# A change to a kernel

A Trainium2 kernel in raw Bass. Each change is traced through the code before it is run; then its result is given, and at the end why.

## The inputs

From the reference program:

~~~python
D_MODEL = 1024
BATCH = 1
SEQ = 1024
DEPTH = 1
HEAD_DIM = 64
Q_BLOCK = 128
EPS = 1e-6
A_HEADS = 8
A_W = A_HEADS * HEAD_DIM
B_HEADS = 8
B_W = B_HEADS * HEAD_DIM
B_Q_RANK = 256
B_KV_RANK = 128
IDX_HEADS = 8
IDX_DIM = 32
IDX_TOPK_MAX = 256
C_GROUPS = ((128, 1), (512, 4), (2048, 16))
C_HEADS_PER_GROUP = 4
C_HEADS = C_HEADS_PER_GROUP * len(C_GROUPS)
C_W = C_HEADS * HEAD_DIM
IN_WIDTHS = (A_W, A_W, A_W, A_HEADS, A_W,
             B_Q_RANK, B_KV_RANK, IDX_DIM, IDX_HEADS, B_W,
             C_W, C_W, C_W, C_W,
             D_MODEL, D_MODEL, D_MODEL)
D_IN = sum(IN_WIDTHS)
kernel_name = "hybrid_fox_dsa_dilated_gated"
F32 = jnp.float32
_drawn_inputs = setup_inputs
def setup_inputs(seed: int = 0) -> dict:
    key = jax.random.key(seed)
    ks = jax.random.split(key, 16)
    nrm = lambda k, shape, fan_in: jax.random.normal(k, shape, F32) * (fan_in ** -0.5)
    return {
        "x": jax.random.normal(ks[0], (BATCH, SEQ, D_MODEL), F32),
        "norm_g": 1.0 + 0.05 * jax.random.normal(ks[1], (DEPTH, D_MODEL), F32),
        "w_in": nrm(ks[2], (DEPTH, D_MODEL, D_IN), D_MODEL),
        "b_forget": 1.0 + 0.5 * jax.random.normal(ks[3], (DEPTH, A_HEADS), F32),
        "g_cq": 1.0 + 0.05 * jax.random.normal(ks[4], (DEPTH, B_Q_RANK), F32),
        "w_uq": nrm(ks[5], (DEPTH, B_Q_RANK, B_W), B_Q_RANK),
        "w_uq_idx": nrm(ks[6], (DEPTH, B_Q_RANK, IDX_HEADS * IDX_DIM), B_Q_RANK),
        "g_ckv": 1.0 + 0.05 * jax.random.normal(ks[7], (DEPTH, B_KV_RANK), F32),
        "w_ukv": nrm(ks[8], (DEPTH, B_KV_RANK, 2 * HEAD_DIM), B_KV_RANK),
        "w_a": nrm(ks[9], (DEPTH, A_W, D_MODEL), A_W),
        "w_b": nrm(ks[10], (DEPTH, B_W, D_MODEL), B_W),
        "w_c": nrm(ks[11], (DEPTH, C_W, D_MODEL), C_W),
        "w_o": nrm(ks[12], (DEPTH, D_MODEL, D_MODEL), D_MODEL),
        "final_g": 1.0 + 0.05 * jax.random.normal(ks[13], (D_MODEL,), F32),
    }
def setup_inputs(seed=0):
    import zlib
    import numpy as np
    out = dict(_drawn_inputs(seed))
    spreads = {}
    factors = {'g_ckv': 6.884}
    for name, (base, spread) in spreads.items():
        noise = np.random.default_rng([zlib.crc32(name.encode()), seed]).standard_normal(out[name].shape)
        drawn = base * np.exp(spread * noise) if base else spread * noise
        out[name] = __import__('jax').numpy.asarray(drawn.astype(out[name].dtype))
    for name, factor in factors.items():
        out[name] = (out[name] * factor).astype(out[name].dtype)
    return out
~~~

## The kernel

This version passes the check below. Parts that the changes do not touch are left out, as marked.

~~~python
from contextlib import ExitStack
import numpy as np
import concourse.bass as bass
from concourse import mybir
P = 128
D = 1024
T = 1024
KC = D // P
TB = T // P
HALF = 512
HD = 64
A_HEADS, B_HEADS, C_HEADS, IDX_HEADS = 8, 8, 12, 8
IDX_DIM = 32
TOPK = 256
PICKS = 6
BY_ACT = (4, 5)
EPS = 1e-6
SCALE = HD ** -0.5
C_GROUPS = ((128, 1), (512, 4), (2048, 16))
NEG = -1e30
CAUSAL = -1e38
WIDTHS = (("qa", 512), ("ka", 512), ("va", 512), ("fa", 8), ("za", 512), ("cq", 256), ("ckv", 128), ("kidx", 32),
          ("widx", 8), ("zb", 512), ("qc", 768), ("kc", 768), ("vc", 768), ("zc", 768), ("ga", D), ("gb", D), ("gc", D))
COL, at = {}, 0
# ... lines 25 to 29 left out
ALU = mybir.AluOpType
ACTF = mybir.ActivationFunctionType
RAW = 3
SPL = 3
EARLY = 1
RATE_B = 0.84
PTS = 4
RELUS = 3
IDX_BLOCKS = ((7,), (6,), (5,), (4,), (3, 2))
LOW = 32
ROWS = P
PW = 432
NCH = {"a": 4, "b": 4, "c": 6}
def c_slope(h):
    return float(np.float32(2.0 ** (-8.0 * (h + 1) / C_HEADS)))
def build_plan():
    plan, uses, blocks = [], [0] * 4, []
    count = {"ring": 0, "tp": 0, "hs": 0, "S": 0, "L": 0, "unit": 0, "z": 0, "zt": 0, "qk": 0}
    tiles, unit_of_tp, units_seen, last_split = {}, [], [], {}
    def use(b):
        uses[b] += 1
        return b, uses[b] - 1
    def ring():
        count["ring"] += 1
        return use(2 + count["ring"] % 2)
    def nxt(name, n=1):
        count[name] += n
        return count[name] - n
    def step(kind, **kw):
        plan.append((kind, kw))
        return kw
    later, defer = [], [False]
    def flush_later():
        while later:
            later.pop(0)()
    soon = []
    def flush_soon():
        while soon:
            soon.pop(0)()
    def split(br, c):
        for t in range(2):
            z = step("z_split", c=c, th=t, zn=count["z"] - 2 + t, hs=nxt("hs"), br=br)
            last_split[br, t] = z["hs"]
    def multiply(br, c, th):
        share = ring()
        step("share", br=br, c=c, th=th, u=share)
        step("z_product", br=br, c=c, th=th, zn=nxt("z"), share=share, held=last_split.get((br, th)))
    def shared(br, c):
        for th in range(2):
            share = ring()
            step("share", br=br, c=c, th=th, u=share)
            step("z_shared", br=br, c=c, th=th, zn=nxt("z"), share=share, held=last_split.get((br, th)))
        split(br, c)
    def tile_pieces(kind, c, src, chunks=KC, parts=1, **kw):
        u = [use(0), use(1)]
        tiles[kind, c] = u
# ... lines 86 to 117 left out
    def tile(*args, **kw):
        for _ in tile_pieces(*args, **kw):
            pass
    fill, owed = [], [0.0]
    def pump(pieces):
        waiting = len(soon)
        owed[0] += pieces
        while owed[0] >= 1 and fill:
            owed[0] -= 1
            flush_later()
            try:
                next(fill[0])
            except StopIteration:
                fill.pop(0)
                owed[0] += 1
                continue
            while waiting and soon:
                waiting -= 1
                soon.pop(0)()
        while waiting and soon:
            waiting -= 1
            soon.pop(0)()
        if not fill:
            owed[0] = 0.0
    def flush():
        while fill:
            pump(1)
        flush_later()
        flush_soon()
    picking = [("bit", n) for n in range(32)] + [("bound", 0), ("above", 0), ("above", 1), ("count", 0), ("equal", 0), ("equal", 1)]
    picking += [(kind, i) for i in range(2, TB) for kind in ("ties", "mask")]
    def pick():
        if picking:
            kind, n = picking.pop(0)
            step(kind, n=n)
# ... lines 153 to 158 left out
            def logits():
                x = units[s]
                x["slots"] = 2 if x["W"] > HALF else 1
                x.update(S=nxt("S", x["slots"]), L=nxt("L", 2), unit=nxt("unit"))
                units_seen.append(x)
                plan.append(("logits", x))
            def turn(x, groups):
                for g in x["groups"][groups]:
                    g.update(use=ring(), tp=nxt("tp"))
                    unit_of_tp.append(x)
                step("turn", unit=x, groups=groups)
# ... lines 170 to 209 left out
    def attend(br, after):
        units, before = [], {}
        for ch in range(NCH[br]):
            def next_fill(ch=ch):
                if br != "c" or ch:
                    flush()
                    fill.extend(qkv(br, ch + 1) if ch + 1 < NCH[br] else after())
            def v_turns(ch=ch):
                for half in range(2):
                    tiles["V" + br, ch, half] = ring()
                    step("v_turn", br=br, ch=ch, half=half, use=tiles["V" + br, ch, half])
            at = len(units)
            before.setdefault(at, []).append(next_fill)
            if br == "c" and ch == 0:
                before.setdefault(2, []).append(lambda: step("gates"))
                before.setdefault(4, []).append(lambda: step("gate_sums", u=[ring(), ring()]))
                before.setdefault(6, []).append(lambda: step("gate_split"))
            before.setdefault(at + 1, []).append(v_turns)
            if br == "a":
                for i in range(4):
                    def bcast(h=2 * ch + i % 2, th=i // 2):
                        tiles["negc", h, th] = ring()
                        step("c_bcast", h=h, th=th, u=tiles["negc", h, th])
                    before.setdefault(at - 5 + i if ch else (0, 0, 2, 3)[i], []).append(bcast)
            for b in range(TB):
                W = {0: P * min(b + 1, 2), 1: P * (b % 2 + 1), 2: P}[ch // 2] if br == "c" else P * (b + 1)
                units.append(dict(br=br, ch=ch, b=b, W=W))
        pair_run(units, before, 0.8)
    def qkv(br, ch, parts=1):
        return [tile_pieces(w + br, ch, "h", parts=parts) for w in "qkv"]
    def share_turns(br):
        for half in range(2):
            step("share_turn", br=br, half=half, use=ring(), hs=nxt("hs"))
# ... lines 243 to 262 left out
    def x_pair(first, kp):
        step("x_turn", parts=[(2 * kp, first, 2), (2 * kp + 1, first, 2)], use=use(kp), hs=nxt("hs"))
    def x_turns(chunks):
        for kc in chunks:
            step("x_turn", parts=[(kc, TB // 2, 4)], use=use(kc % 4), hs=nxt("hs"))
    def turn_back(half, parts, free=None):
        for i, part in enumerate(parts):
            a = step("back", half=half, part=part, use=use(i % 4) if free else ring())
            if part < 3:
                a["hs"] = nxt("hs")
    def tokens(tb, chunks=range(KC)):
        step("tokens", tb=tb, chunks=chunks)
# ... lines 275 to 310 left out
    def project(kind, c, th):
        if kind == "b_q":
            step(kind, c=c, th=th, u=ring())
        else:
            step(kind, c=c, th=th, u=ring(), hs=nxt("hs"))
            low[kind, c] = count["hs"]
    pump(2)
    for th in range(2):
# ... lines 319 to 326 left out
        def end():
            if h in (1, 2):
                project("i_q", 1, h - 1)
            pump(1)
# ... lines 331 to 340 left out
        for half in range(2):
# ... lines 342 to 348 left out
    defer[0] = False
    step("phase", name="c_merge")
    flush_later()
    while fill:
        pump(1)
        a = next(a for kind, a in reversed(plan) if kind == "block")
        b = blocks[a["n"]]
        if a["th"] == 0 and (b["kind"] == "gc" or b["base"] == 0 and (b["kind"] == "wc" or b["c"] in (2, 4))):
            pick()
    flush()
    assert not picking
# ... lines 360 to 374 left out
    for half in range(2):
# ... lines 376 to 379 left out
def hybrid_layer_kernel(nc, x, norm_g, w_in, b_forget, g_cq, w_uq, w_uq_idx, g_ckv, w_ukv, w_a, w_b, w_c, w_o, final_g,
                        out):
    plan, blocks, info = build_plan()
    tiles, units = info["tiles"], info["units"]
    with ExitStack() as ctx:
        def sb(name, shape, dt=F32, es=ctx):
            return es.enter_context(nc.sbuf_tensor(name, shape, dt))
        def psum(name, cols):
            return ctx.enter_context(nc.psum_tensor(name, [P, cols], F32))
        def sem(name):
            return ctx.enter_context(nc.semaphore(name))
        hs = sb("hs", [P, 2, KC, T], F32R)
        w_raw = sb("w_raw", [P, RAW, 4, P])
        w_hl = sb("w_hl", [P, SPL, 2, 4, P], F32R)
        score = sb("score", [P, P * TB * (TB + 1) // 2])
        rowsT = sb("rowsT", [ROWS, T], F32R)
        sel = sb("sel", [ROWS, A_HEADS, HD], F32R)
        ident = sb("ident", [P, P])
        tri_b = sb("tri_b", [P, P], BF16)
# ... lines 399 to 411 left out
        def at(kib, name, shape, dt=F32):
            with ExitStack() as es:
                if kib:
                    sb(name + "_below", [P, int(kib * 256)], F32, es)
                return sb(name, shape, dt, es)
# ... lines 417 to 426 left out
        f_raw, f_cum = at(92, "f_raw", [A_HEADS, T]), at(88, "f_cum", [A_HEADS, T])
# ... lines 428 to 432 left out
        Y = {"c": at(0, "yc", [P, 6, T]), "a": at(0, "ya", [P, 4, T]), "b": at(64, "yb", [P, 4, T])}
        Q = {"c": [at(k, f"qc{k}", [P, T]) for k in (24, 36)],
             "a": [at(k, f"qa{k}", [P, 2, T], F32R) for k in (80, 16)]}
        K = {"c": [at(k, f"kc{k}", [P, T]) for k in (28, 40)],
             "a": [at(k, f"ka{k}", [P, 2, T], F32R) for k in (88, 56)]}
        V = {"c": [at(k, f"vc{k}", [P, TB, P]) for k in (32, 44)], "a": [at(k, f"va{k}", [P, TB, P]) for k in (68, 24)],
             "b": at(96, "vb", [P, TB, HD])}
        VT = {"c": at(48, "vtc", [P, T]), "a": at(72, "vta", [P, T])}
        PR = {"c": at(52, "pc", [P, 2, 2 * P]), "a": at(28, "pa", [P, 2, T]), "b": at(32, "pb", [P, 2, T])}
        PT = {"c": at(54, "ptc", [P, 4, 4, P]), "a": at(36, "pta", [P, 4, 4, P]), "b": at(40, "ptb", [P, 4, 4, P])}
        idle_out, ties = at(96, "idle_out", [P, T], BF16), at(96, "ties", [P, T], F16)
        idle_out8, state = at(71, "idle_out8", [P, 6 * P], U8), at(71.75, "state", [P, 10, PICKS], I32)
        bits, cand, keep, pos, val, thr, over, above, carry, need = (state[:, i, :] for i in range(10))
        pos, val, thr, over, need = (t.bitcast(F32) for t in (pos, val, thr, over, need))
        bmc = at(62, "bmc", [P, 2, 2 * P])
        negc = [at(k, f"negc{k}", [P, T]) for k in (44, 48, 52, 64)]
        khb, qb, srow = at(80, "khb", [P, 2, T], F32R), at(88, "qb", [P, 2, 2, HALF], F32R), at(76, "srow", [P, T])
        statT, natS = at(24, "statT", [8, 3, T]), at(36, "natS", [P, TB, 3, 2, 4])
        eS, wS, shareN = at(37, "eS", [P, 3, TB, 4]), at(38, "wS", [P, 3, TB, 4]), at(39, "shareN", [P, TB, 3, 4])
        mxS = at(40, "mxS", [P, TB, 4])
        shareC, selC = at(64, "shareC", [ROWS, T], F32R), at(68, "selC", [ROWS, C_HEADS, HD], F32R)
        YH = {"c": at(0, "ych", [P, 6, T], F32R), "a": at(0, "yah", [P, 4, T], F32R), "b": at(64, "ybh", [P, 4, T], F32R)}
        YL = {"c": at(24, "ycl", [P, 6, T], F32R), "a": at(16, "yal", [P, 4, T], F32R), "b": at(0, "ybl", [P, 4, T], F32R)}
# ... lines 456 to 462 left out
        bank = [psum(f"bank{i}", HALF) for i in range(4)]
# ... lines 464 to 466 left out
        qb_dram = nc.dram_tensor("qb_scratch", [B_HEADS // 2, P, T], F32, kind="Internal").ap()
        kb_dram = nc.dram_tensor("kb_scratch", [P, 2, T], F32R, kind="Internal").ap()
        vb_dram = nc.dram_tensor("vb_scratch", [P, TB, HD], F32, kind="Internal").ap()
        m_dram = nc.dram_tensor("merged_scratch", [KC, P, T], F32, kind="Internal").ap()
        consts_in, fg_in, xo_in = sem("consts_in"), sem("fg_in"), sem("xo_in")
        x_in = [sem(f"x_in{i}") for i in range(TB)]
        m_stored, m_loaded = [sem(f"m_stored{i}") for i in range(2)], [sem(f"m_loaded{i}") for i in range(2)]
# ... lines 474 to 476 left out
        bank_full = [sem(f"bank_full{i}") for i in range(4)]
        bank_free = [sem(f"bank_free{i}") for i in range(4)]
        slot_full, slot_free, logit_ready = sem("slot_full"), sem("slot_free"), sem("logit_ready")
# ... lines 480 to 486 left out
        forget_sum, forget_log, gates_ready, bias_in = (sem(n) for n in
            ("forget_sum", "forget_log", "gates_ready", "bias_in"))
        cum_ready, kidx_high, kidx_low = sem("cum_ready"), sem("kidx_high"), sem("kidx_low")
        rows_zero, cum_high, cum_low = sem("rows_zero"), sem("cum_high"), sem("cum_low")
        qk_high = sem("qk_high")
        kv_spilled, q_spilled = sem("kv_spilled"), sem("q_spilled")
        relu_used, score_done = sem("relu_used"), sem("score_done")
        cand_ready, act_counted = sem("cand_ready"), sem("act_counted")
        bias_ready, sel_ready = sem("bias_ready"), sem("sel_ready")
# ... lines 496 to 503 left out
        act_chain, dve_chain = sem("act_chain"), sem("dve_chain")
        ended = {e: sem(f"ended_{e}") for e in ("pe", "act", "dve", "pool")}
        def full(eng, u):
            eng.wait_ge(bank_full[u[0]], u[1] + 1)
        def freed(eng, u):
            eng.wait_ge(bank_free[u[0]], u[1] + 1)
        def claim(pe, u):
            if u[1]:
                pe.wait_ge(bank_free[u[0]], u[1])
        def phase_end(eng, name, k):
            if name == "pool":
                eng.sem_inc(ended[name], 1)
            else:
                eng.drain().then_inc(ended[name], 1)
            if name != "pe":
                for other in ended:
                    if other != name:
                        eng.wait_ge(ended[other], k)
        def block_done(eng, n):
            if blocks[n]["last"]:
                full(eng, blocks[n]["done"])
            else:
                eng.wait_ge(w_used, sum(not b["last"] for b in blocks[:n + 1]))
# ... lines 527 to 530 left out
            def cols(w, col, width=P):
                return w[rows, col:col + width].rearrange("(k p) c -> p k c", p=P)
# ... lines 533 to 540 left out
        def v_tokens(br, ch, t, b):
            g = ch // 2 if br == "c" else 0
            if g == 1:
                return t.rearrange("q (x r) -> q r x", r=4)[:, b // 2, (b % 2) * P:(b % 2 + 1) * P]
            return t[:, b * P:(b + 1) * P]
        def score_of(i):
            o = P * i * (i + 1) // 2
            return score[:, o:o + P * (i + 1)]
        def wo_of(half, cc):
            return wo_hl[half][:, (cc + KC // 2) % KC]
        def gate_of(br, c, th):
            if br == "b" and c == KC - 1:
                return last_gate[:, th * HALF:(th + 1) * HALF]
            return tm[:, 2 * (c % 2) + th, :]
        def logit_bias(u, hh):
            if u["br"] == "a":
                return negc[(2 * u["ch"] + hh) % 4][:, 0:u["W"]]
            if u["br"] == "b":
                return score_of(u["b"])
            return bmc[:, hh, 0:P] if u["ch"] // 2 == 2 else bmc[:, hh, 2 * P - u["W"]:2 * P]
        def stats_of(u, hh):
            if u["br"] == "c":
                h4 = 2 * (u["ch"] % 2) + hh
                return stat[:, u["ch"] // 2, u["b"], 0, h4:h4 + 1], stat[:, u["ch"] // 2, u["b"], 1, h4:h4 + 1]
            k, h = (u["L"] + hh) % 8, 2 * u["ch"] + hh
            return nmax[:, k:k + 1], den[:, u["b"], h:h + 1]
        def slot_of(u, hh):
            if u["slots"] == 2:
                return u["S"] + hh, slot[(u["S"] + hh) % 2][:, 0:u["W"]]
            return u["S"], slot[u["S"] % 2][:, hh * HALF:hh * HALF + u["W"]]
        def last_slot(u):
            return u["S"] + u["slots"] - 1
        steps = {}
        for kind, a in plan:
# ... lines 575 to 578 left out
        last_S, last_pv, last_logit = {}, {}, {}
        for u in units:
            last_S[u["br"], u["ch"]] = last_slot(u)
            last_pv[u["br"], u["ch"]] = u["pv"]
            last_logit[u["br"], u["ch"]] = u["L"] + 1
        units_c = [u for u in units if u["br"] == "c"]
        stat_uses = [a["use"] for a in steps["stat_turn"]]
        share_uses = {br: [a["use"] for a in steps["share_turn"] if a["br"] == br] for br in "cab"}
        shares = {"c": shareC, "a": rowsT, "b": rowsT}
        def turned_room(eng, grp):
            if grp["tp"] >= PTS:
                full(eng, info["unit_of_tp"][grp["tp"] - PTS]["pv"])
        def stat_rows(a):
            g, half = a["g"], a["half"]
            y, src = statT[:, g, :], bank[a["use"][0]][0:8, :]
            if g == 0:
                y = y[:, half * HALF:(half + 1) * HALF]
            elif g == 1:
                y = y.rearrange("q (x r) -> q r x", r=4)[:, 2 * half:2 * half + 2, :]
                src = src.rearrange("q (r x) -> q r x", r=2)
            else:
                y = y.rearrange("q (u c) -> q c u", c=16)[:, 8 * half:8 * half + 8, :]
                src = src.rearrange("q (c u) -> q c u", c=8)
            return y, src
# ... lines 603 to 636 left out
        def _(pool):
            g = nc.gpsimd
            chain = [0]
            def then(ins):
                chain[0] += 1
                ins.then_inc(pool_consts, 1)
                pool.wait_ge(pool_consts, chain[0])
# ... lines 644 to 663 left out
            def load_first_sums(branches):
                for c in range(2):
                    pool.wait_ge(m_stored[c], 16 * (KC // 2) * branches)
                    pool.dma_start(ms[:, c, :], m_dram[c]).then_inc(m_loaded[c], 16)
            def load_q(ch, half):
                src = qb_dram[ch][:, half * HALF:(half + 1) * HALF]
                pool.dma_start(qb[:, half, 1, :].bitcast(F32), src).then_inc(qb_in[half], 16)
            k = 0
            for kind, a in plan:
# ... lines 673 to 698 left out
                elif kind == "nat_split":
                    j = a["part"]
                    if j % 2:
                        kk = slice(2 * j, 2 * j + 2)
                        pool.wait_ge(nat_high, j + 1)
                        g.tensor_tensor(pw_hl[:, kk, 1, :], pw_raw[:, kk, :], pw_hl[:, kk, 0, :].bitcast(F32),
                                        ALU.subtract).then_inc(nat_low[1], 1)
                elif kind == "pw_split":
                    pool.wait_ge(pw_high, 1)
                    g.tensor_tensor(ix_hl[:, 1], ix_raw[:], ix_hl[:, 0].bitcast(F32), ALU.subtract).then_inc(pw_low, 1)
                    g.tensor_tensor(uq_hl[:, 1], uq_raw[:], uq_hl[:, 0].bitcast(F32), ALU.subtract).then_inc(pw_low, 1)
                    for r, s in ((0, 0), (1, 0), (2, 1)):
                        ins = g.tensor_tensor(ukv_hl[:, 1, r, :], ukv_raw[:, s, :], ukv_hl[:, 0, r, :].bitcast(F32),
# ... lines 712 to 719 left out
                elif kind == "b_q" and a["th"]:
                    freed(pool, a["u"])
                    pool.dma_start(qb_dram[a["c"]], bq_raw[:]).then_inc(q_spilled, 16)
                elif kind == "i_stage":
                    pool.wait_ge(low_ready, a["low"])
                    if a["h"] >= 2:
                        pool.wait_ge(slot_full, len(IDX_BLOCKS) * (a["h"] - 1))
# ... lines 727 to 755 left out
        def _(pe):
            def split_product(out_, wh, wl, mh, ml, start, stop):
                pe.matmul(out_, wh, mh, start=start, stop=False)
                pe.matmul(out_, wh, ml, start=False, stop=False)
                return pe.matmul(out_, wl, mh, start=False, stop=stop)
            k = 0
            for kind, a in plan:
# ... lines 763 to 853 left out
                elif kind == "i_dots":
# ... lines 855 to 862 left out
                    for i in a["rows"]:
                        W = (i + 1) * P
# ... lines 865 to 870 left out
                elif kind == "v_turn":
# ... lines 872 to 875 left out
                    for j in range(4):
                        ins = pe.transpose(bank[a["use"][0]][:, j * P:(j + 1) * P],
                                           v_tokens(br, a["ch"], VT[br][:], 4 * a["half"] + j), ident[:])
                    ins.then_inc(bank_full[a["use"][0]], 1)
                elif kind == "c_bcast":
                    pe.wait_ge(cum_low, 1)
                    pe.wait_ge(sel_ready, 1)
                    u, th = a["u"], a["th"]
                    claim(pe, u)
                    pe.matmul(bank[u[0]][:], sel[:, a["h"], 0:1].to_broadcast([ROWS, P]), rowsT[:, th * HALF:(th + 1) * HALF],
                              start=True, stop=True).then_inc(bank_full[u[0]], 1)
                elif kind == "logits":
                    br, W = a["br"], a["W"]
                    if br != "b" and a["b"] == 0:
                        for w in "qk":
                            for u in tiles[w + br, a["ch"]]:
# ... lines 892 to 1016 left out
        def _(act):
            A = nc.scalar.activation
            chain = [0]
            done = [0]
            def then(ins):
                chain[0] += 1
                ins.then_inc(act_chain, 1)
                act.wait_ge(act_chain, chain[0])
# ... lines 1025 to 1038 left out
            def split_nat(j):
                kk = slice(2 * j, 2 * j + 2)
                act.wait_ge(nat_in[j], 48)
                A(pw_hl[:, kk, 0, :], pw_raw[:, kk, :], ACTF.Copy).then_inc(nat_high, 1)
            k = counted = 0
            for kind, a in plan:
# ... lines 1045 to 1052 left out
                    def root(i):
                        act.wait_ge(var_ready, i + 1)
                        A(rstd[:, 1, i:i + 1], rstd[:, 0, i:i + 1], ACTF.Sqrt).then_inc(root_ready, 1)
# ... lines 1056 to 1087 left out
                elif kind == "back":
# ... lines 1089 to 1091 left out
                    if part < 3:
                        dst = ckv_hl[:, 0, ts] if part == 2 else cq_hl[:, 0, part, ts]
                        A(dst, bank[u[0]][:], ACTF.Copy, scale=gq[:, part:part + 1]).then_inc(high_ready, 1)
                    else:
                        A(kidx_hl[:, ts], bank[u[0]][:], ACTF.Copy).then_inc(kidx_high, 1)
                elif kind == "pw_split":
                    act.wait_ge(tok_full, TB)
# ... lines 1099 to 1109 left out
                elif kind == "gate_sums":
                    for half, u in enumerate(a["u"]):
                        full(act, u)
                        A(f_raw[:, half * HALF:(half + 1) * HALF], bank[u[0]][0:A_HEADS, :],
                          ACTF.Copy).then_inc(bank_free[u[0]], 1)
                elif kind == "gate_split":
                    act.wait_ge(cum_ready, 1)
                    act.wait_ge(rows_zero, 1)
                    A(rowsT[0:A_HEADS, :], f_cum[:], ACTF.Copy).then_inc(cum_high, 1)
                elif kind == "b_k":
                    for th, u in enumerate(a["u"]):
                        full(act, u)
                        A(iq_hl[1][:, 0, th * HALF:(th + 1) * HALF], bank[u[0]][:], ACTF.Copy).then_inc(high_ready, 1)
                elif kind == "b_v":
                    u = a["u"][0]
                    full(act, u)
                    A(v_st[:].rearrange("p b d -> p (b d)"), bank[u[0]][:], ACTF.Copy).then_inc(bank_free[u[0]], 1)
                elif kind == "q_split":
                    ch, half = a["ch"], a["half"]
                    act.wait_ge(qb_in[half], 16 * (ch + 1))
                    A(qb[:, half, 0, :], qb[:, half, 1, :].bitcast(F32), ACTF.Copy).then_inc(q_high, 1)
                elif kind in ("b_q", "i_q"):
                    c, th, u = a["c"], a["th"], a["u"]
# ... lines 1133 to 1142 left out
                    full(act, u)
                    A(dst[:, th * HALF:(th + 1) * HALF], bank[u[0]][:], ACTF.Copy, scale=scale).then_inc(done_sem, 1)
                elif kind == "i_dots":
                    act.wait_ge(slot_full, a["S"] + 1)
                    if a["n"] >= RELUS:
                        act.wait_ge(relu_used, a["n"] - RELUS + 1)
                    W = sum((i + 1) * P for i in a["rows"])
                    A(relu_t[:, a["n"] % RELUS, 0:W], slot[a["S"] % 2][:, 0:W], ACTF.Relu).then_inc(slot_free, 1)
                elif kind in ("qc", "qa", "kc", "ka", "vc", "va"):
# ... lines 1152 to 1156 left out
                        act.wait_ge(kv_spilled, 32)
                    elif what != "v" and a["c"] >= 2 and th == 0:
                        act.wait_ge(slot_full, last_S[br, a["c"] - 2] + 1)
                    full(act, a["u"][th])
                    if kind in ("qa", "ka"):
                        if kind == "ka" and a["c"] == 1 and th == 0:
                            for s in range(2):
                                act.wait_ge(m_stored[s], 16 * (KC // 2))
                        A(dst[:, 0, th * HALF:(th + 1) * HALF], bank[th][:], ACTF.Copy,
                          scale=SCALE if what == "q" else 1.0).then_inc(qk_high, 1)
                        continue
                    d, src = dst[:, th * HALF:(th + 1) * HALF], bank[th][:]
                    if br == "c" and a["c"] // 2 == 2:
                        d = dst[:].rearrange("p (c u) -> p u c", c=16)[:, 32 * th:32 * th + 32, :]
                        src = src.rearrange("p (u c) -> p u c", c=16)
                    A(d, src, ACTF.Copy, scale=SCALE if what == "q" else 1.0).then_inc(bank_free[th], 1)
                elif kind == "v_turn":
                    br = a["br"]
                    if a["ch"] >= 2 and a["half"] == 0:
                        full(act, last_pv[br, a["ch"] - 2])
                    full(act, a["use"])
                    A(V[br][a["ch"] % 2][:, 4 * a["half"]:4 * a["half"] + 4, :].rearrange("p b c -> p (b c)"), bank[a["use"][0]][:],
                      ACTF.Copy).then_inc(bank_free[a["use"][0]], 1)
                elif kind == "c_bcast":
                    if a["h"] >= 4:
                        act.wait_ge(logit_ready, last_logit["a", a["h"] // 2 - 2] + 1)
                    u, th = a["u"], a["th"]
                    full(act, u)
                    A(negc[a["h"] % 4][:, th * HALF:(th + 1) * HALF], bank[u[0]][:], ACTF.Copy,
                      scale=-1.0).then_inc(bank_free[u[0]], 1)
                elif kind == "logits":
                    if a["br"] == "c" and a["b"] == 0:
                        g = a["ch"] // 2
                        if a["ch"]:
                            act.wait_ge(logit_ready, last_logit["c", a["ch"] - 1] + 1)
                        else:
                            act.wait_ge(pool_consts, 12)
# ... lines 1194 to 1198 left out
                elif kind == "exp":
                    if a["unit"]:
                        full(act, units[a["unit"] - 1]["groups"][-1]["use"])
                    for hh in range(2):
                        act.wait_ge(logit_ready, a["L"] + hh + 1)
                        mx, dn = stats_of(a, hh)
                        ins = A(PR[a["br"]][:, hh, 0:a["W"]], slot_of(a, hh)[1], ACTF.Exp, bias=mx, scale=-1.0, accum_out=dn)
# ... lines 1206 to 1216 left out
                elif kind == "pv":
# ... lines 1218 to 1223 left out
                    else:
                        y = v_tokens(br, ch, y, b)
                    A(y, src, ACTF.Copy).then_inc(bank_free[a["pv"][0]], 1)
                elif kind == "bit":
                    act.wait_ge(cand_ready, a["n"] + 1)
                    for j in BY_ACT:
                        W = P * (j + 3)
# ... lines 1231 to 1234 left out
                elif kind == "stat_turn":
                    if a["half"] == 0:
                        full(act, a["use"])
                        y, src = stat_rows(a)
                        A(y, src, ACTF.Copy).then_inc(bank_free[a["use"][0]], 1)
                elif kind == "stat_back":
                    full(act, a["use"])
                    A(natS[:].rearrange("p i g a h -> p (i g a h)"), bank[a["use"][0]][:, 0:TB * 24],
                      ACTF.Copy).then_inc(bank_free[a["use"][0]], 1)
                    act.wait_ge(share_diff, 1)
                    A(eS[:], eS[:], ACTF.Exp).then_inc(share_exp, 1)
                elif kind == "share_turn":
                    full(act, a["use"])
                    act.wait_ge(rows_zero, 2 if a["br"] == "c" else 1)
                    n = C_HEADS if a["br"] == "c" else A_HEADS
                    A(shares[a["br"]][0:n, a["half"] * HALF:(a["half"] + 1) * HALF], bank[a["use"][0]][0:n, :],
                      ACTF.Copy).then_inc(high_ready, 1)
                elif kind == "z":
                    br, c, th = a["br"], a["c"], a["th"]
                    full(act, a["u"][th])
                    if a["held"] is not None:
                        act.wait_ge(low_ready, a["held"] + 1)
                    A(tm[:, 2 * th, :], bank[th][:], ACTF.Tanh, scale=0.5).then_inc(z_tanh, 1)
                elif kind == "z_early":
                    th = a["th"]
                    full(act, a["u"][th])
                    full(act, tiles["Va", NCH["a"] - 1, 1])
                    if a["c"]:
                        act.wait_ge(early_done, 2 * (a["c"] - 1) + th + 1)
                    A(tm_early[:, th, :], bank[th][:], ACTF.Tanh, scale=0.5).then_inc(z_tanh, 1)
                elif kind == "z_split":
                    th = a["th"]
                    act.wait_ge(z_mul, a["zn"] + 1)
                    A(YH[a["br"]][:, a["c"], th * HALF:(th + 1) * HALF], tm[:, 2 * th + 1, :], ACTF.Copy).then_inc(high_ready, 1)
                elif kind == "g":
                    br, c, th = a["br"], a["c"], a["th"]
# ... lines 1271 to 1301 left out
        def _(dve):
# ... lines 1303 to 1305 left out
            def then(ins):
                chain[0] += 1
                ins.then_inc(dve_chain, 1)
                dve.wait_ge(dve_chain, chain[0])
# ... lines 1310 to 1322 left out
            def next_bit(n):
                if n == 0:
                    dve.wait_ge(pool_causal, PICKS)
                    for j in range(PICKS):
                        W = P * (j + 3)
# ... lines 1328 to 1341 left out
            def count(j, op):
                W = P * (j + 3)
                return v.tensor_scalar(idle_out8[:, 0:W] if W <= 6 * P else idle_out[:, 0:W], score_of(j + 2),
                                       cand[:, j:j + 1].bitcast(F32), None, op, ALU.add, accum_out=val[:, j:j + 1])
            def low_of(dst, src, hi):
                v.tensor_tensor(dst, src, hi.bitcast(F32), ALU.subtract).then_inc(low_ready, 1)
            def zero_rows(rows):
                v.tensor_scalar(rows[:].rearrange("p (i t) -> p i t", t=P), ident[0:ROWS, :].unsqueeze(1).to_broadcast(
                    [ROWS, TB, P]), 0.0, None, ALU.mult).then_inc(rows_zero, 1)
            def spread(to, heads):
                d = to.shape[2]
                then(v.tensor_copy(to[:], ident[0:ROWS, 0:heads].unsqueeze(2).to_broadcast([ROWS, heads, d])))
                v.tensor_copy(to[LOW:LOW + heads], ident[LOW:LOW + heads, LOW:LOW + heads].unsqueeze(2).to_broadcast(
                    [heads, heads, d])).then_inc(sel_ready, 1)
            def m_split_low(cc):
                dve.wait_ge(m_high, cc + 1)
                v.scalar_tensor_tensor(hs[:, 1, cc, :], mT[:, cc, :], 0.25, hs[:, 0, cc, :].bitcast(F32), ALU.mult,
                                       ALU.subtract).then_inc(m_low, 1)
            k = 0
            for kind, a in plan:
                if kind == "phase":
                    k += 1
                    if k > 1:
                        phase_end(dve, "dve", k - 1)
                    if a["name"] == "x":
                        dve.wait_ge(pool_consts, 2)
                        zero_rows(rowsT)
                        spread(sel, A_HEADS)
                    if a["name"] == "b":
                        dve.wait_ge(pool_consts, 16)
                elif kind == "x_norm":
                    def variance(i):
                        dve.wait_ge(ssq_ready, i + 1)
                        v.tensor_scalar(rstd[:, 0, i:i + 1], ssq[:, i:i + 1], 1.0 / D, EPS, ALU.mult, ALU.add).then_inc(
                            var_ready, 1)
                    first, last = a["blocks"]
# ... lines 1378 to 1428 left out
                elif kind == "x_turn":
                    dve.wait_ge(high_ready, a["hs"] + 1)
                    b = a["use"][0]
                    for part, (kc, first, n) in enumerate(a["parts"]):
                        ts = slice(first * P, (first + n) * P)
                        ins = v.scalar_tensor_tensor(hs[:, 1, kc, ts], bank[b][:, part * n * P:(part + 1) * n * P],
                                                     gn[:, kc:kc + 1], hs[:, 0, kc, ts].bitcast(F32), ALU.mult,
                                                     ALU.subtract)
                    ins.then_inc(bank_free[b], 1)
                    if a["hs"] == 2 * KC - 1:
                        for x_turn in steps["x_turn"]:
# ... lines 1440 to 1444 left out
                elif kind == "gates":
                    dve.wait_ge(bias_in, 16)
                    v.tensor_tensor(f_sum[:], fnat, f_bias[:, 0:1, :].to_broadcast([P, TB, A_HEADS]), ALU.add).then_inc(
                        forget_sum, 1)
                    dve.wait_ge(forget_sum, 1)
                    dve.wait_ge(forget_log, 1)
                    v.scalar_tensor_tensor(fnat, f_sum[:], 0.0, f_log[:], ALU.min, ALU.subtract).then_inc(gates_ready, 1)
                elif kind == "gate_sums":
                    for u in a["u"]:
                        freed(dve, u)
                    v.tensor_tensor_scan(f_cum[:], f_raw[:], f_raw[:], 0.0, ALU.add, ALU.min).then_inc(cum_ready, 1)
                elif kind == "gate_split":
                    dve.wait_ge(cum_high, 1)
                    v.tensor_tensor(rowsT[LOW:LOW + A_HEADS, :], f_cum[:], rowsT[0:A_HEADS, :].bitcast(F32),
                                    ALU.subtract).then_inc(cum_low, 1)
                elif kind in ("qa", "ka"):
                    th, ts = a["th"], slice(a["th"] * HALF, (a["th"] + 1) * HALF)
                    t = (Q if kind == "qa" else K)["a"][a["c"] % 2]
                    dve.wait_ge(qk_high, a["n"] + 1)
                    v.scalar_tensor_tensor(t[:, 1, ts], bank[th][:], SCALE if kind == "qa" else 1.0, t[:, 0, ts].bitcast(F32),
                                           ALU.mult, ALU.subtract).then_inc(bank_free[th], 1)
                elif kind == "b_k":
                    for th, u in enumerate(a["u"]):
# ... lines 1468 to 1473 left out
                elif kind == "q_split":
                    ch, half = a["ch"], a["half"]
                    dve.wait_ge(q_high, 2 * ch + half + 1)
                    v.tensor_tensor(qb[:, half, 1, :], qb[:, half, 1, :].bitcast(F32), qb[:, half, 0, :].bitcast(F32),
                                    ALU.subtract).then_inc(q_low, 1)
                elif kind == "i_q":
                    c, th, u = a["c"], a["th"], a["u"]
# ... lines 1481 to 1500 left out
                        dve.wait_ge(relu_used, a["n"] + 1)
                        dve.sem_inc(score_done, len(a["rows"]))
                elif kind == "logits":
                    for hh in range(2):
                        slope = 2.0 ** (-(2 * a["ch"] + hh + 1)) if a["br"] == "b" else 1.0
                        s, o = slot_of(a, hh)
                        dve.wait_ge(slot_full, s + 1)
                        if a["br"] == "a" and a["b"] in (0, 4):
                            freed(dve, tiles["negc", 2 * a["ch"] + hh, a["b"] // 4])
                        if a["br"] == "c" and a["b"] == 0:
                            dve.wait_ge(bias_ready, 2 * a["ch"] + hh + 1)
                        if a["br"] == "a":
                            diagonal = o[:, a["W"] - P:a["W"]]
                            then(v.tensor_tensor(diagonal, diagonal, tri_b[:], ALU.add))
                        v.tensor_tensor_reduce(o, o, logit_bias(a, hh), -slope, 0.0, ALU.add, ALU.min,
                                               stats_of(a, hh)[0]).then_inc(logit_ready, 1)
                elif kind == "bit":
                    next_bit(a["n"])
# ... lines 1519 to 1678 left out
_INS = ["x", "norm_g", "w_in", "b_forget", "g_cq", "w_uq", "w_uq_idx", "g_ckv", "w_ukv", "w_a", "w_b", "w_c", "w_o",
        "final_g"]
_OUTS = [((1, T, D), "float32")]
def kernel(**inputs):
# ... lines 1683 to 1688 left out
    for name in _INS:
        a = _np.ascontiguousarray(inputs[name])
        arrays[f"in_{name}_dram"] = a
        args.append(nc.dram_tensor(f"in_{name}_dram", a.shape, _mybir.dt.from_np(a.dtype), kind="ExternalInput").ap())
    for i, (shape, dtype) in enumerate(_OUTS):
        dt = _mybir.dt.from_np(_np.dtype(dtype))
        args.append(nc.dram_tensor(f"out_{i}_dram", shape, dt, kind="ExternalOutput").ap())
# ... lines 1696 to 1699 left out
~~~

## The check

Each version is built for the chip and then run in the instruction-level simulator with its race detector on. The run must end, and the outputs must be finite and agree with the reference within bounds. A version can fail by a data race, a semaphore race, a deadlock, NaN or inf, wrong values, a read of memory that it has not written, or a refusal by the build. The simulator fills memory that was never written with NaN and refuses most reads of bytes that still belong to an earlier tile.

## Change 1, to the kernel above

~~~diff
--- before.py
+++ after.py
@@ -223,14 +223,11 @@
             if br == "c" and ch == 0:
                 before.setdefault(2, []).append(lambda: step("gates"))
                 before.setdefault(4, []).append(lambda: step("gate_sums", u=[ring(), ring()]))
-                before.setdefault(6, []).append(lambda: step("gate_split"))
+                before.setdefault(6, []).append(lambda: step("gate_row", h=1))
             before.setdefault(at + 1, []).append(v_turns)
             if br == "a":
-                for i in range(4):
-                    def bcast(h=2 * ch + i % 2, th=i // 2):
-                        tiles["negc", h, th] = ring()
-                        step("c_bcast", h=h, th=th, u=tiles["negc", h, th])
-                    before.setdefault(at - 5 + i if ch else (0, 0, 2, 3)[i], []).append(bcast)
+                for h in range(2 * ch, 2 * ch + 2) if ch else ():
+                    before.setdefault(at - 7 + 2 * (h % 2), []).append(lambda h=h: step("gate_row", h=h))
             for b in range(TB):
                 W = {0: P * min(b + 1, 2), 1: P * (b % 2 + 1), 2: P}[ch // 2] if br == "c" else P * (b + 1)
                 units.append(dict(br=br, ch=ch, b=b, W=W))
@@ -349,10 +346,14 @@
     defer[0] = False
     step("phase", name="c_merge")
     flush_later()
+    shares_done = False
     while fill:
         pump(1)
         a = next(a for kind, a in reversed(plan) if kind == "block")
         b = blocks[a["n"]]
+        if b["kind"] == "wc" and not shares_done:
+            shares_done = True
+            step("gate_row", h=0)
         if a["th"] == 0 and (b["kind"] == "gc" or b["base"] == 0 and (b["kind"] == "wc" or b["c"] in (2, 4))):
             pick()
     flush()
@@ -392,6 +393,8 @@
         w_raw = sb("w_raw", [P, RAW, 4, P])
         w_hl = sb("w_hl", [P, SPL, 2, 4, P], F32R)
         score = sb("score", [P, P * TB * (TB + 1) // 2])
+        with ExitStack() as es:
+            negc_rows = sb("negc_rows", [P, T], F32, es)
         rowsT = sb("rowsT", [ROWS, T], F32R)
         sel = sb("sel", [ROWS, A_HEADS, HD], F32R)
         ident = sb("ident", [P, P])
@@ -445,7 +448,7 @@
         bits, cand, keep, pos, val, thr, over, above, carry, need = (state[:, i, :] for i in range(10))
         pos, val, thr, over, need = (t.bitcast(F32) for t in (pos, val, thr, over, need))
         bmc = at(62, "bmc", [P, 2, 2 * P])
-        negc = [at(k, f"negc{k}", [P, T]) for k in (44, 48, 52, 64)]
+        negc = [at(64, "negc64", [P, T]), negc_rows, at(48, "negc48", [P, T]), at(52, "negc52", [P, T])]
         khb, qb, srow = at(80, "khb", [P, 2, T], F32R), at(88, "qb", [P, 2, 2, HALF], F32R), at(76, "srow", [P, T])
         statT, natS = at(24, "statT", [8, 3, T]), at(36, "natS", [P, TB, 3, 2, 4])
         eS, wS, shareN = at(37, "eS", [P, 3, TB, 4]), at(38, "wS", [P, 3, TB, 4]), at(39, "shareN", [P, TB, 3, 4])
@@ -467,6 +470,7 @@
         qb_dram = nc.dram_tensor("qb_scratch", [B_HEADS // 2, P, T], F32, kind="Internal").ap()
         kb_dram = nc.dram_tensor("kb_scratch", [P, 2, T], F32R, kind="Internal").ap()
         vb_dram = nc.dram_tensor("vb_scratch", [P, TB, HD], F32, kind="Internal").ap()
+        cum_dram = nc.dram_tensor("cum_scratch", [A_HEADS, T], F32, kind="Internal").ap()
         m_dram = nc.dram_tensor("merged_scratch", [KC, P, T], F32, kind="Internal").ap()
         consts_in, fg_in, xo_in = sem("consts_in"), sem("fg_in"), sem("xo_in")
         x_in = [sem(f"x_in{i}") for i in range(TB)]
@@ -487,7 +491,7 @@
         forget_sum, forget_log, gates_ready, bias_in = (sem(n) for n in
             ("forget_sum", "forget_log", "gates_ready", "bias_in"))
         cum_ready, kidx_high, kidx_low = sem("cum_ready"), sem("kidx_high"), sem("kidx_low")
-        rows_zero, cum_high, cum_low = sem("rows_zero"), sem("cum_high"), sem("cum_low")
+        rows_zero, cum_stored, negc_in = sem("rows_zero"), sem("cum_stored"), [sem(f"negc_in{i}") for i in range(4)]
         qk_high = sem("qk_high")
         kv_spilled, q_spilled = sem("kv_spilled"), sem("q_spilled")
         relu_used, score_done = sem("relu_used"), sem("score_done")
@@ -581,6 +585,7 @@
             last_S[u["br"], u["ch"]] = last_slot(u)
             last_pv[u["br"], u["ch"]] = u["pv"]
             last_logit[u["br"], u["ch"]] = u["L"] + 1
+        last_share_c = [a["u"] for a in steps["share"] if a["br"] == "c"][-1]
         units_c = [u for u in units if u["br"] == "c"]
         stat_uses = [a["use"] for a in steps["stat_turn"]]
         share_uses = {br: [a["use"] for a in steps["share_turn"] if a["br"] == br] for br in "cab"}
@@ -720,6 +725,17 @@
                 elif kind == "b_q" and a["th"]:
                     freed(pool, a["u"])
                     pool.dma_start(qb_dram[a["c"]], bq_raw[:]).then_inc(q_spilled, 16)
+                elif kind == "gate_sums":
+                    pool.wait_ge(cum_ready, 1)
+                    pool.dma_start(cum_dram, f_cum[:]).then_inc(cum_stored, 16)
+                elif kind == "gate_row":
+                    h = a["h"]
+                    pool.wait_ge(cum_stored, 16)
+                    if h == 0:
+                        full(pool, last_share_c)
+                    if h >= 4:
+                        pool.wait_ge(logit_ready, last_logit["a", h // 2 - 2] + 1)
+                    pool.dma_start(negc[h % 4][:], cum_dram[h:h + 1, :].to_broadcast([P, T])).then_inc(negc_in[h % 4], 16)
                 elif kind == "i_stage":
                     pool.wait_ge(low_ready, a["low"])
                     if a["h"] >= 2:
@@ -877,13 +893,6 @@
                         ins = pe.transpose(bank[a["use"][0]][:, j * P:(j + 1) * P],
                                            v_tokens(br, a["ch"], VT[br][:], 4 * a["half"] + j), ident[:])
                     ins.then_inc(bank_full[a["use"][0]], 1)
-                elif kind == "c_bcast":
-                    pe.wait_ge(cum_low, 1)
-                    pe.wait_ge(sel_ready, 1)
-                    u, th = a["u"], a["th"]
-                    claim(pe, u)
-                    pe.matmul(bank[u[0]][:], sel[:, a["h"], 0:1].to_broadcast([ROWS, P]), rowsT[:, th * HALF:(th + 1) * HALF],
-                              start=True, stop=True).then_inc(bank_full[u[0]], 1)
                 elif kind == "logits":
                     br, W = a["br"], a["W"]
                     if br != "b" and a["b"] == 0:
@@ -1110,12 +1119,8 @@
                 elif kind == "gate_sums":
                     for half, u in enumerate(a["u"]):
                         full(act, u)
-                        A(f_raw[:, half * HALF:(half + 1) * HALF], bank[u[0]][0:A_HEADS, :],
-                          ACTF.Copy).then_inc(bank_free[u[0]], 1)
-                elif kind == "gate_split":
-                    act.wait_ge(cum_ready, 1)
-                    act.wait_ge(rows_zero, 1)
-                    A(rowsT[0:A_HEADS, :], f_cum[:], ACTF.Copy).then_inc(cum_high, 1)
+                        A(f_raw[:, half * HALF:(half + 1) * HALF], bank[u[0]][0:A_HEADS, :], ACTF.Copy,
+                          scale=-1.0).then_inc(bank_free[u[0]], 1)
                 elif kind == "b_k":
                     for th, u in enumerate(a["u"]):
                         full(act, u)
@@ -1157,6 +1162,8 @@
                         act.wait_ge(kv_spilled, 32)
                     elif what != "v" and a["c"] >= 2 and th == 0:
                         act.wait_ge(slot_full, last_S[br, a["c"] - 2] + 1)
+                    if kind == "ka" and a["c"] == 0 and th == 0:
+                        act.wait_ge(cum_stored, 16)
                     full(act, a["u"][th])
                     if kind in ("qa", "ka"):
                         if kind == "ka" and a["c"] == 1 and th == 0:
@@ -1177,13 +1184,6 @@
                     full(act, a["use"])
                     A(V[br][a["ch"] % 2][:, 4 * a["half"]:4 * a["half"] + 4, :].rearrange("p b c -> p (b c)"), bank[a["use"][0]][:],
                       ACTF.Copy).then_inc(bank_free[a["use"][0]], 1)
-                elif kind == "c_bcast":
-                    if a["h"] >= 4:
-                        act.wait_ge(logit_ready, last_logit["a", a["h"] // 2 - 2] + 1)
-                    u, th = a["u"], a["th"]
-                    full(act, u)
-                    A(negc[a["h"] % 4][:, th * HALF:(th + 1) * HALF], bank[u[0]][:], ACTF.Copy,
-                      scale=-1.0).then_inc(bank_free[u[0]], 1)
                 elif kind == "logits":
                     if a["br"] == "c" and a["b"] == 0:
                         g = a["ch"] // 2
@@ -1245,7 +1245,7 @@
                     A(eS[:], eS[:], ACTF.Exp).then_inc(share_exp, 1)
                 elif kind == "share_turn":
                     full(act, a["use"])
-                    act.wait_ge(rows_zero, 2 if a["br"] == "c" else 1)
+                    act.wait_ge(rows_zero, 1 if a["br"] == "c" else 2)
                     n = C_HEADS if a["br"] == "c" else A_HEADS
                     A(shares[a["br"]][0:n, a["half"] * HALF:(a["half"] + 1) * HALF], bank[a["use"][0]][0:n, :],
                       ACTF.Copy).then_inc(high_ready, 1)
@@ -1365,7 +1365,6 @@
                         phase_end(dve, "dve", k - 1)
                     if a["name"] == "x":
                         dve.wait_ge(pool_consts, 2)
-                        zero_rows(rowsT)
                         spread(sel, A_HEADS)
                     if a["name"] == "b":
                         dve.wait_ge(pool_consts, 16)
@@ -1452,11 +1451,7 @@
                 elif kind == "gate_sums":
                     for u in a["u"]:
                         freed(dve, u)
-                    v.tensor_tensor_scan(f_cum[:], f_raw[:], f_raw[:], 0.0, ALU.add, ALU.min).then_inc(cum_ready, 1)
-                elif kind == "gate_split":
-                    dve.wait_ge(cum_high, 1)
-                    v.tensor_tensor(rowsT[LOW:LOW + A_HEADS, :], f_cum[:], rowsT[0:A_HEADS, :].bitcast(F32),
-                                    ALU.subtract).then_inc(cum_low, 1)
+                    v.tensor_tensor_scan(f_cum[:], f_raw[:], f_raw[:], 0.0, ALU.add, ALU.max).then_inc(cum_ready, 1)
                 elif kind in ("qa", "ka"):
                     th, ts = a["th"], slice(a["th"] * HALF, (a["th"] + 1) * HALF)
                     t = (Q if kind == "qa" else K)["a"][a["c"] % 2]
@@ -1501,12 +1496,15 @@
                         dve.wait_ge(relu_used, a["n"] + 1)
                         dve.sem_inc(score_done, len(a["rows"]))
                 elif kind == "logits":
+                    if a["br"] == "a" and (a["ch"], a["b"]) == (NCH["a"] - 1, 0):
+                        dve.wait_ge(logit_ready, last_logit["a", a["ch"] - 1] + 1)
+                        zero_rows(rowsT)
                     for hh in range(2):
                         slope = 2.0 ** (-(2 * a["ch"] + hh + 1)) if a["br"] == "b" else 1.0
                         s, o = slot_of(a, hh)
                         dve.wait_ge(slot_full, s + 1)
-                        if a["br"] == "a" and a["b"] in (0, 4):
-                            freed(dve, tiles["negc", 2 * a["ch"] + hh, a["b"] // 4])
+                        if a["br"] == "a" and a["b"] == 0:
+                            dve.wait_ge(negc_in[(2 * a["ch"] + hh) % 4], 16 * (a["ch"] // 2 + 1))
                         if a["br"] == "c" and a["b"] == 0:
                             dve.wait_ge(bias_ready, 2 * a["ch"] + hh + 1)
                         if a["br"] == "a":
~~~

### Trace

1. Hunks in order.
 - Plan: `gate_split` goes. `gate_row` h=1 enters branch c at unit index 6. `c_bcast` goes, with its `ring()` uses, and rows 2 to 7 are stepped in branch a.
 - c_merge: `gate_row` h=0 after the first block of kind `wc`.
 - Memory: `negc_rows` is opened and closed just before `rowsT`. `negc` becomes 64, `negc_rows`, 48, 52; the one at 44 goes. `cum_dram` is new.
 - Semaphores: `cum_high` and `cum_low` go; `cum_stored` and four `negc_in` come.
 - `last_share_c` is defined.
 - Pool: a store of `f_cum` and one broadcast load per head.
 - PE and Act: the `c_bcast` branches go. Act loses `gate_split`, negates `f_raw`, and waits `cum_stored` before `ka` 0.
 - `share_turn` swaps its `rows_zero` values.
 - DVE: `zero_rows(rowsT)` moves to chunk 3 of a, the scan uses max, and the logits wait on `negc_in`.

2. Does the scan still give a prefix sum? Before, with raw values not above 0, min(state + raw, raw) kept the sum. Now `scale=-1.0` makes raw not below 0, and max(state + raw, raw) again keeps the sum, starting from 0.0. The result is the negated cumulative sum, which the old Act copy produced with its own `scale=-1.0`. The head row no longer goes through F32R high and low parts, so precision does not fall.

3. Who writes the loaded bytes? DVE's scan increments `cum_ready`; Pool waits `cum_ready` 1, then stores `f_cum` with `cum_stored` += 16. Every `gate_row` has `pool.wait_ge(cum_stored, 16)`, the full count, before reading `cum_dram`. The Trainium skill's DMA page says that queue order alone does not order two DMAs and that the full completion count does; that is the wait used. All eight rows are written by the one store. A repeated source is allowed by the same page, and the destination names each byte once. The DMA is SBUF to DRAM and back, never PSUM.

4. `f_cum` lies at 88 to 92 KiB and `ka` 0 at 88 to 96. Can Act overwrite `f_cum` while the store reads it? `if kind == "ka" and a["c"] == 0 and th == 0` waits `cum_stored` 16, so th=0 and th=1 both follow it. DVE writes the half at 92, where `f_raw` was, after `qk_high`, and its own scan had to finish for the store to begin. Other tenants of 88 after the c phase come behind Pool's `gate_row` h=1 wait and its phase increment. Closed.

5. `negc_rows` has P x T x 4 = 4096 bytes per partition and closes before `rowsT` of ROWS = 128 by T opens, so both take the same address. Rows 1 and 5 go there (h % 4 = 1).
 - Is `rowsT` written or read earlier? The zeroing in phase x is gone, `gate_split` is gone and the broadcast matmul is gone; `shares["c"]` is `shareC`. So h=1 lands in unused bytes.
 - h=5 waits `last_logit["a", 0] + 1`, chunk 0's last read.
 - At chunk 3, b=0, DVE waits `last_logit["a", 2] + 1`, which covers heads 4 and 5, then zeroes. Row 7 is index 3, so head 7 does not touch it. No later row uses index 1.

6. `rows_zero` counts: formerly `rowsT` was 1 and `shareC` 2. With `rowsT` moved to a's chunk 3, `shareC` becomes 1 and `rowsT` 2. `share_turn` now waits 1 for c, 2 for a and b. The DVE line that zeroes `shareC` is left out, but the old value 2 for c fixes it as the only other increment. Act's high copy follows the zeroing; DVE's low rows follow Act. Counts agree.

7. `negc_in` by hand.
 - Chunk 0: indices 0 and 1, wait 16.
 - Chunk 1: heads 2, 3, indices 2 and 3, wait 16*(0+1) = 16.
 - Chunk 2: heads 4, 5, indices 0 and 1, wait 32.
 - Chunk 3: heads 6, 7, wait 32.
 Could a second load's early increments fill the first wait? Head 4 is issued only after chunk 0's logits, and those follow the wait for 16. The same holds for 5, 6 and 7. The load covers all T columns, so dropping the b=4 wait loses nothing.

8. Row 0 goes to 64 to 68, where `shareC` lives. `full(pool, last_share_c)` waits for the last c share matmul. That matmul itself follows the Act and DVE writes of `shareC`, so both the reads and the writes are behind it. `bmc` ends at 64 and `selC` starts at 68: no overlap. `idle_out8` starts at 71. Lines 456 to 462, which place some further buffers, are left out, so a hidden tenant cannot be tested.

9. Rows 2 and 3 at 48 and 52 are loaded at units 8-7 = 1 and 8-5 = 3 of branch a, behind the phase end in which Pool waits for the other engines. Printed tenants `vtc` (48), `pc` (52) and `ptc` (54 to 62) belong to c. `ka` 1 starts at 56 and `ptb` ends at 48, so neither touches them.

10. Can Pool's new waits stall the machine?
 - `gate_sums` on Pool waits for DVE's scan, which needs PE and Act steps of the same plan entry or earlier.
 - `gate_row` h=0 waits for a share that the first `wc` block should follow, since that product takes all of c's shared outputs; `merge` and `tile_pieces` are partly left out, so the exact order is not shown.
 - h=4 is stepped at 16-7 = 9 and needs unit 7; h=6 at 17 needs unit 15. Both are earlier units. `pair_run` is left out. No printed cycle appears.

11. Removed waits. PE's `sel_ready` 1 also guarded `sel` for later shares. `spread(sel, ...)` still increments it, and c's shares need the second spread; the share branch on PE is left out. The removed bank claims go with the removed `ring()` uses, so the use counts stay consistent because the plan recomputes them. No new PSUM access is added beyond the same `gate_sums` copy.

12. Legality: Pool issues DMAs and semaphore waits, Act's Copy with an immediate scale is already used there, and DVE's scan changes only its second operation. Semaphores grow by 3 net and SBUF by nothing.

13. Weighing: no fault has been found. The riskiest access is the row 0 load over `shareC` in c_merge, closed by `full(pool, last_share_c)`; next is `rowsT` shared with rows 1 and 5, closed by the wait on `last_logit["a", 2] + 1` ahead of `zero_rows(rowsT)`. The remaining doubt is in the left-out placements and step order. The forecast is that the version will pass.

Verdict before the run: it passes the check (chance of passing: 80 in 100).

### Result

The version passed the check. It also gave the right result on a Trainium2 chip.

## Why change 1 passed

A near version failed with a data race:

~~~text
RaceCondition: Single-core race (core 0)
WRITE(rowsT) without proper synchronization with prior op READ(negc_rows) which is DVE instruction #1044, but this WRITE is only synchronized with DVE instructions through #1043.
Prior Instruction I-14885 : DVE TENSOR_TENSOR_REDUCE_ADD_MIN wait:S[dve_chain]>=377 out=[dt.float32@slot1_set:[[1024, 128], [1, 1024]], dt.float32@nmax_set+7:[[8, 128], [1, 1]]] in=[dt.float32@slot1_set:[[1024, 128], [1, 1024]], dt.float32@negc_rows_set:[[1024, 128], [1, 1024]], 0, -1] isa_opcode=174 verify=True op_name=TENSOR_TENSOR_REDUCE_ADD_MIN rd1_en=True subdim=0 shape=CustomDveShape.TTSS imm2=0.0 row=1 perf_max=0 stateful=False 
[cut]
~~~

From that version to this one:

~~~diff
--- before.py
+++ after.py
@@ -1498,4 +1498,5 @@
                 elif kind == "logits":
                     if a["br"] == "a" and (a["ch"], a["b"]) == (NCH["a"] - 1, 0):
+                        dve.wait_ge(logit_ready, last_logit["a", a["ch"] - 1] + 1)
                         zero_rows(rowsT)
                     for hh in range(2):
~~~

The riskiest point is the shared address of `negc_rows` and `rowsT`. `negc_rows` closes before `rowsT` opens, so rows 1 and 5 of the forget sums lie in the bytes that `zero_rows(rowsT)` later clears.

The last reader of those bytes is the logits step of the third chunk of branch a, for head 5. Its `tensor_tensor_reduce` takes `negc[5 % 4]`, which is `negc_rows`, on DVE. The zeroing also runs on DVE, at the start of the last chunk. `dve.wait_ge(logit_ready, last_logit["a", a["ch"] - 1] + 1)` makes it wait for that read to complete.

The near version lacks only this line. Its message names the pair: WRITE(rowsT) against READ(negc_rows) by DVE instruction #1044, ordered only through #1043. The read covers 1024 columns and uses `nmax` column 7, so it is likely head 5 in the unit with b = 7. Instruction #1043 is then likely the diagonal add, which `then` waits for.

The rule comes from the message: the checker does not accept place in DVE's queue as completion. The Vector engine page states the same for a read after a write on one engine. No run of the near version on a chip is shown.

The trace in hindsight. Step 5 decided it: it put rows 1 and 5 on `rowsT` and named the wait on `last_logit["a", 2] + 1` ahead of the zeroing, the very line the near version lacks. Step 13 ranked that second, behind row 0 over `shareC`.

A slip in step 5 changes nothing: 4096 bytes per partition is T x 4, not P x T x 4.

Step 8 rested partly on left-out placements and on PE waits that are not printed. Step 10 leaned on `merge`, `tile_pieces` and `pair_run`, and step 6 inferred the zeroing of `shareC` from the old count. The pass settles for this build that no left-out tenant raced with row 0, that the `rowsT` count of 2 and `shareC` count of 1 are met, and that Pool's new waits do not deadlock.

To carry over. When a buffer is made to share bytes with one that the same engine later writes, look for a wait on the completion of the last reader, even where reader and writer are both on DVE.
